# A change to a kernel

A Trainium2 kernel in raw Bass. Each change is traced through the code before it is run; then its result is given, and at the end why.

## The inputs

From the reference program:

~~~python
D_MODEL = 1024
BATCH = 1
SEQ = 128
DEPTH = 1
DEC_BATCH = 1
DEC_SEQ = 1024
PAST_LEN = 128
GRID_W = 64
D_MIX = D_MODEL
D_POOL = D_MIX // 2
POOL_WINDOWS = (2, 4, 8, 16)
POOL_GROUP = D_POOL // len(POOL_WINDOWS)
D_SSM = D_MIX - D_POOL
SSM_P = 16
SSM_G = D_SSM // SSM_P
SSM_N = 64
D_FF = 4 * D_MODEL
EPS = 1e-6
kernel_name = "hybrid_pool_s5_dit_prefix_step"
F32 = jnp.float32
_drawn_inputs = setup_inputs
def setup_inputs(seed: int = 0) -> dict:
    key = jax.random.key(seed)
    ks = iter(jax.random.split(key, 40))
    def nrm(shape, scale):
        return jax.random.normal(next(ks), shape, F32) * scale
    n_idx = jnp.arange(SSM_N, dtype=F32)
    return {
        "x_prompt": nrm((BATCH, SEQ, D_MODEL), 1.0),
        "x_sample": nrm((DEC_BATCH, DEC_SEQ, D_MODEL), 1.0),
        "state_ssm": nrm((DEC_BATCH, DEPTH, 2, SSM_G, SSM_N, 2), 0.3),
        "c": nrm((DEC_BATCH, D_MODEL), 1.0),
        "c_ctx": nrm((D_MODEL,), 1.0),
        "norm_mix": 1.0 + nrm((DEPTH, D_MODEL), 0.02),
        "norm_mlp": 1.0 + nrm((DEPTH, D_MODEL), 0.02),
        "w_ada": nrm((DEPTH, D_MODEL, 6 * D_MODEL), 0.5 * D_MODEL ** -0.5),
        "b_ada": nrm((DEPTH, 6 * D_MODEL), 0.02),
        "w_in": nrm((DEPTH, D_MODEL, D_MIX), D_MODEL ** -0.5),
        "w_out": nrm((DEPTH, D_MIX, D_MODEL), D_MIX ** -0.5),
        "pool_w": nrm((DEPTH, len(POOL_WINDOWS), POOL_GROUP, POOL_GROUP), POOL_GROUP ** -0.5),
        "pool_scale": 1.0 + nrm((DEPTH, D_POOL), 0.1),
        "ssm_a_re": -0.5 + nrm((DEPTH, 2, SSM_G, SSM_N), 0.01),
        "ssm_a_im": math.pi * n_idx + nrm((DEPTH, 2, SSM_G, SSM_N), 0.01),
        "ssm_log_dt": jax.random.uniform(next(ks), (DEPTH, 2, SSM_G), F32,
                                         math.log(1e-3), math.log(1e-1)),
        "ssm_b_re": nrm((DEPTH, 2, SSM_G, SSM_N, SSM_P), (0.5 / SSM_P) ** 0.5),
        "ssm_b_im": nrm((DEPTH, 2, SSM_G, SSM_N, SSM_P), (0.5 / SSM_P) ** 0.5),
        "ssm_c_re": nrm((DEPTH, 2, SSM_G, SSM_P, SSM_N), (0.5 / SSM_N) ** 0.5),
        "ssm_c_im": nrm((DEPTH, 2, SSM_G, SSM_P, SSM_N), (0.5 / SSM_N) ** 0.5),
        "ssm_d": nrm((DEPTH, SSM_G, SSM_P), 1.0),
        "ssm_w_glu": nrm((DEPTH, D_SSM, D_SSM), D_SSM ** -0.5),
        "w_mlp1": nrm((DEPTH, D_MODEL, D_FF), D_MODEL ** -0.5),
        "w_mlp2": nrm((DEPTH, D_FF, D_MODEL), D_FF ** -0.5),
        "norm_out": 1.0 + nrm((D_MODEL,), 0.02),
    }
def setup_inputs(seed=0):
    import zlib
    import numpy as np
    out = dict(_drawn_inputs(seed))
    spreads = {}
    factors = {'state_ssm': 4.738,
     'norm_mix': 3.119,
     'norm_mlp': 6.582,
     'pool_scale': 2.874,
     'ssm_a_re': 4.353,
     'ssm_c_re': 5.579,
     'ssm_c_im': 5.411,
     'norm_out': 2.856}
    for name, (base, spread) in spreads.items():
        noise = np.random.default_rng([zlib.crc32(name.encode()), seed]).standard_normal(out[name].shape)
        drawn = base * np.exp(spread * noise) if base else spread * noise
        out[name] = __import__('jax').numpy.asarray(drawn.astype(out[name].dtype))
    for name, factor in factors.items():
        out[name] = (out[name] * factor).astype(out[name].dtype)
    return out
~~~

## The kernel

This version passes the check below. Parts that the changes do not touch are left out, as marked.

~~~python
import concourse.bass as bass
from concourse import mybir
F32 = mybir.dt.float32
F32R = mybir.dt.float32r
ALU = mybir.AluOpType
ACT = mybir.ActivationFunctionType
P = 128
D = 1024
KB = D // P
LAT, CTX = 1024, 128
T = LAT + CTX
TT = T // P
TG = 384
NG = T // TG
L = 8
CL, CC = LAT // L, CTX // L
CH = CL + CC
NR, NK = 16, CH // 16
KL = CL // 16
G, N, SP = 32, 64, 16
Q = 2 * G
# ... lines 22 to 32 left out
GB = G // 2
# ... lines 34 to 45 left out
KBYTE = 1024
RESERVED = 16 * KBYTE + 128
def build(nc, x_prompt, x_sample, state_ssm, vectors, w_ada, b_ada, w_in, w_out, pool_w, ssm_a_re, ssm_a_im, ssm_log_dt, ssm_b_re, ssm_b_im, ssm_c_re, ssm_c_im, ssm_d,
          ssm_w_glu, w_mlp1, w_mlp2, norm_out, inv_count, y_prompt, y_sample, new_state):
    V, S, PE, GP = nc.vector, nc.scalar, nc.tensor, nc.gpsimd
    def at(name, shape, offset, dt=F32):
        return nc.alloc_sbuf_tensor_at(name, list(shape), dt, offset=offset)
    R_X, R_W, R_RAW, R_A, R_U, R_P, R_S, R_C = (RESERVED + k * 512 for k in (0, 144, 208, 240, 304, 340, 376, 395))
    XH = at("x_hi", [P, KB, T], R_X, F32R)
    XL = at("x_lo", [P, KB, T], R_X + 36 * KBYTE, F32R)
    WH = [at(f"w_hi{i}", [P, 1024], R_W + i * 8 * KBYTE, F32R) for i in range(4)]
    WL = [at(f"w_lo{i}", [P, 1024], R_W + i * 8 * KBYTE + 4 * KBYTE, F32R) for i in range(4)]
    RAW = [at(f"raw{i}", [P, 1024], R_RAW + i * 4 * KBYTE) for i in range(4)]
# ... lines 59 to 81 left out
    PT = [tiny(f"pow_tmp{i}", [P, 4, Q]) for i in range(2)]
    assert small[0] <= R_P
    B1 = at("b_bar", [P, Q, SP], R_C)
    PR = at("pow_re", [P, L + 1, Q], R_C + 4096)
    PI = at("pow_im", [P, L + 1, Q], R_C + 6400)
    ID = at("identity", [P, P], R_C + 8704)
    AQ = at("a8_im_signed", [P, Q], R_C + 9216)
    ADA = [at(f"ada_cols{i}", [P, 2, KB], R_C + 9728 + 64 * i) for i in range(4)]
    COL = at("vector_cols", [P, 36], R_C + 9984)
    CONST = at("constants", [P, 4], R_C + 10144)
    EPSB, CSG, ONE = CONST[:, 0:1], CONST[:, 1:2], CONST[0:1, 2:4]
    STATS = at("stats", [P, 3, TT], R_C + 10176)
    STAT = [STATS[:, i, :] for i in range(3)]
    H0S = at("first_states", [P, Q], R_C + 10304)
    PROJ = [at(f"proj{i}", [P, L, CH], R_U + 9216 + i * 4608) for i in range(2)]
    WB = [at("to_state_a", [P, 2, GB, P], R_A), at("to_state_b", [P, 2, GB, P], R_W + 16 * KBYTE)]
    U = [at(f"u_chunks{i}", [P, GB, CH], R_U + i * 9216) for i in range(2)]
    H = [at("states_a", [P, G, NR, NK], R_P), at("states_b", [P, G, NR, NK], R_X + 18 * KBYTE)]
    E = [at("block_sums_a", [P, G, NK], R_S + 7680), at("block_sums_b", [P, G, NK], R_X + 72448)]
    FIN = at("ctx_final", [P, Q], R_C + 9472)
# ... lines 102 to 109 stand in the diff
    TPQ = at("fold_pq", [P, 1152], R_S)
# ... lines 111 to 118 stand in the diff
    PAD0 = at("padded", [P, FLAT], R_X + 36 * KBYTE + 8960)
    CTXB = at("ctx_sums", [P, CTX], R_X + 36 * KBYTE + 14144)
    PWS = at("pool_w_sb", [P, 4, P], R_X + 36 * KBYTE + 15872)
    INV = at("inv_count_b", [P, T], R_S + 4608)
    ACC = at("acc", [P, TT, D], R_U)
    YR = at("y_rows", [P, 4, T], R_U)
    YH = at("y_hi", [P, 4, TG], R_A, F32R)
    YL = at("y_lo", [P, 4, TG], R_A + 6 * KBYTE, F32R)
    STO = at("state_out", [Q, N, 2], R_S + 9216)
# ... lines 128 to 134 left out
    FH = at("f_hi", [P, 2, T], R_A, F32R)
    FL = at("f_lo", [P, 2, T], R_A + 9 * KBYTE, F32R)
# ... lines 137 to 143 left out
    SQ = at("square_dump", [P, D], R_S)
    XT = [at("x_again0", [P, D], R_S + 4608), at("x_again1", [P, D], R_S)]
    BANK = [nc.alloc_psum_tensor(f"bank{i}", [P, 512], F32) for i in range(8)]
    def scratch(name, shape):
        return nc.dram_tensor(name, shape, F32, kind="Internal").ap()
    UD, YD = scratch("u_rows", (512, T)), scratch("ssm_rows", (512, T))
    GD = scratch("gates", (2, 2, D))
    names = ["raw0", "raw1", "raw2", "raw3", "ada_used", "w_hi", "w_split", "mm_act", "mm_dve", "ev_act",
             "ev_dve", "vec_in", "dtab_in", "b_in", "bias0_in", "xt0", "xt1", "xt2", "xt3", "xt4", "xt5", "xt6", "xt7", "xt8", "id_ready", "id_zero", "sgn_ready",
# ... lines 153 to 159 stand in the diff
             "mix_hi", "mix_pool", "mix_ready", "acc", "f_ready", "fin_mm", "fin_ready", "fin_out", "no_in",
             "w2_gated", "gated_ctx", "y_final", "out_w", "tabs", "ada0", "sqr"]
    sem = {n: nc.alloc_semaphore(n) for n in names}
# ... lines 163 to 166 left out
    loc_in = [s.loc_in0, s.loc_in1]
# ... lines 168 to 209 left out
    def rows(buf, r0, r1, shift=0):
# ... lines 211 to 232 left out
    def in_order(ap):
        return ap.rearrange("p (k r j) -> p k r j", r=NR, j=L)
    def u_dst(b, h, j):
        return U[b][j * SP:(j + 1) * SP, 8 * h:8 * h + 8, :]
# ... lines 237 to 242 stand in the diff
        n = WB_ORDER.index(k)
        return BANK[4 + n % 4] if n < 8 else BANK[5 + (n - 8) % 3]
    @block.sync
    def _(sp):
# ... lines 247 to 258 left out
        def load(n, dst, src):
            free(n)
            sp.dma_start(dst, src).then_inc(raw_in[n % 4], 16)
# ... lines 262 to 294 left out
        def store_y(b, h):
            sp.wait_ge(s.y_ev, 2 * (8 * b + 4 * (h + 1)))
            g0 = b * GB + 8 * h
# ... lines 298 to 301 left out
        def load_y(ks, g):
            q = (s.yr0, s.yr1, s.yr2)[g]
            for k in ks:
                dst = YR[:, k, :]
# ... lines 306 to 334 left out
        def load_mlp(i, f0, col):
            n = FIRST_MLP + i
            if i < 2:
                dst, src = RAW[n % 4][:].rearrange("p (k f) -> p k f", k=4), w1_v[:, 4 * i:4 * i + 4, col]
            else:
                dst, src = RAW[n % 4][:], w_mlp2[0, f0, :]
# ... lines 341 to 359 left out
    def _(gp):
        GP.memset(ID[:], 0.0).then_inc(s.id_zero, 1)
        gp.wait_ge(s.id_zero, 1)
        GP.affine_select(out=ID[:], in_=ID[:], compare_op=ALU.not_equal, fill=1.0, base=0, pattern=[[-1, P]],
                         channel_multiplier=1).then_inc(s.id_ready, 1)
        gp.wait_ge(s.id_ready, 1)
        GP.memset(SGN[0:N, :], -1.0).then_inc(s.sgn_ready, 1)
        gp.wait_ge(s.sgn_ready, 1)
        GP.memset(SGN[N:P, :], 1.0).then_inc(s.sgn_ready, 1)
        gp.wait_ge(s.sgn_ready, 2)
        GP.memset(ONE[:], 1.0).then_inc(s.sgn_ready, 1)
# ... lines 371 to 377 left out
        def power_chain():
            done = [0]
            def next_(ins):
                done[0] += 1
                ins.then_inc(s.chain, 1)
                gp.wait_ge(s.chain, done[0])
            gp.wait_ge(s.powers, 1)
            next_(GP.tensor_scalar(AQ[0:N, :], PI[0:N, L, :], 1.0, None, ALU.mult))
            next_(GP.tensor_scalar(AQ[N:P, :], PI[N:P, L, :], -1.0, None, ALU.mult))
            sr, si = (v.rearrange("p (d b g) -> p d b g", d=2, b=2) for v in (PR[:, L, :], AQ[:]))
            for i in range(6):
# ... lines 389 to 391 left out
                next_(GP.tensor_tensor(dr, sr, sr, ALU.mult))
                next_(GP.tensor_tensor(di, si, si, ALU.mult))
                next_(GP.tensor_tensor(dr, dr, di, ALU.subtract))
# ... lines 395 to 400 stand in the diff
            for j in range(1, L, 2):
                gp.dma_start(u_dst(b, h, j), u_src(b, h, j)).then_inc(u_gp[b][h], 16)
        for h in range(2):
            load_u(0, h)
        def skip_weights():
            gp.wait_ge(s.cx_h, 1)
            gp.dma_start(DD[:].rearrange("p g c -> p (g c)"), ssm_d[0].rearrange("g p -> (g p)").partition_broadcast(SP)).then_inc(s.dd_in, 16)
            gp.wait_ge(s.dd_in, 16)
            GP.tensor_tensor(DD[:], DD[:], ID[0:SP, 0:SP].unsqueeze(1).to_broadcast([SP, G, SP]), ALU.mult).then_inc(s.dd_ready, 1)
        gp.wait_ge(s.st_mm, 16)
        for dst, first, second in ((C1, ssm_c_re, ssm_c_im), (C2, ssm_c_im, ssm_c_re)):
            gp.dma_start(dst[0:N], first[:]).then_inc(s.cs_in, 16)
# ... lines 413 to 423 stand in the diff
                  .then_inc(loc_in[b], 16)
        def load_counts(gi):
            if gi:
                gp.wait_ge(s.inv_read, gi)
                gp.wait_ge(s.inv_in, 16 * gi)
            gp.dma_start(INV[:], inv_count[gi].partition_broadcast(P)).then_inc(s.inv_in, 16)
        for b in range(2):
# ... lines 431 to 442 stand in the diff
            if h:
                load_counts(1)
            gp.wait_ge(s.y_ev, 2 * (8 + 4 * (h + 1)))
            g0 = GB + 8 * h
            for j in range(1, L, 2):
                gp.dma_start(yd[:, g0:g0 + 8, j * CH:(j + 1) * CH], Y[1][j * SP:(j + 1) * SP, 8 * h:8 * h + 8, :])\
# ... lines 449 to 462 left out
        for t in range(TT):
# ... lines 464 to 467 left out
            for n in range(2):
                gp.wait_ge(s.gated, 2 * t + n + 1)
                half = slice(n * 512, n * 512 + 512)
                GP.tensor_tensor(ACC[:, t, half], ACC[:, t, half], XT[t % 2][:, half], ALU.add).then_inc(s.acc, 1)
# ... lines 472 to 484 left out
    def _(act):
        act.dma_start(LDT[:], ssm_log_dt[0].rearrange("d g -> (d g)").partition_broadcast(P)).then_inc(s.dtab_in, 16)
        for half in (slice(0, N), slice(N, P)):
# ... lines 488 to 492 left out
        for dst, first, second in ((BX, ssm_b_re, ssm_b_im), (BY, ssm_b_im, ssm_b_re)):
# ... lines 494 to 518 left out
        def round_hi(t, ht, base):
            act.wait_ge(s.aff_a, 4 * (base + t + 1))
            act.wait_ge(s.aff_d, 4 * (base + t + 1))
            S.activation(XH[:, :, t * P:(t + 1) * P], ht[t % len(ht)][:], ACT.Copy).then_inc(s.h_hi, 1)
        def split_hi(w, n):
            raw_landed(act, n)
            if w < N_IN:
                if w >= 2:
                    act.wait_ge(s.in_mm, IN_END[w - 2] + 1)
                elif w == 1:
                    act.wait_ge(s.tr, 4)
# ... lines 530 to 536 stand in the diff
                act.wait_ge(s.mm_act, A_STRAIGHT)
                if w > W_OUT1:
                    act.wait_ge(s.mix_pool, 3)
                    act.wait_ge(s.map_mm, 12)
            else:
                act.wait_ge(s.mm_dve, 18)
            S.activation(w_split_bufs(w)[0][:], RAW[n % 4][:], ACT.Copy).then_inc(s.w_hi, 1)
        act.wait_ge(s.tabs, 2)
        def first_row(part, hf):
# ... lines 546 to 549 left out
            for i in range(2):
                j = 2 * hf + i
                S.activation(ROW0[hf][:, 256 * i:256 * i + 256], BANK[part][32 * j:32 * j + 2, 0:256], ACT.Copy).then_inc(s.row_ready, 1)
# ... lines 553 to 569 left out
        def turned_wb(k):
            b, d, i = k // 8, k // 4 % 2, k % 4
            act.wait_ge(s.wbt_mm, WB_ORDER.index(k) + 1)
            S.activation(WB[b][:, d, 4 * i:4 * i + 4, :].rearrange("p q c -> p (q c)"), wb_bank(k)[:], ACT.Copy)\
             .then_inc(s.wb_ready, 1)
        def project(a):
            i, g = IN_SEQ[a]
            act.wait_ge(s.in_mm, a + 1)
# ... lines 578 to 580 left out
            if i < 4:
                if i >= 2:
                    act.wait_ge(uds[i - 2], 16)
                dst = PROJ[i % 2]
                by_pos = dst[:].rearrange("p j (r k) -> p j r k", r=NR)
                if g < 2:
                    S.activation(by_pos[:, 3 * g:3 * g + 3, :, 0:KL], lat_jrk(src), ACT.Copy).then_inc(s.in_ev, 1)
                else:
                    S.activation(by_pos[:, 6:8, :, 0:KL], lat_jrk(src[:, 0:256]), ACT.Copy).then_inc(s.in_part, 1)
                    S.activation(by_pos[:, :, :, KL], src[:, 256:384].rearrange("p (j c) -> p j c", c=CC), ACT.Copy).then_inc(s.in_ev, 1)
                    act.wait_ge(s.in_ev, a + 1)
                    act.wait_ge(s.in_part, i + 1)
                    act.dma_start(UD[i * P:(i + 1) * P, :].rearrange("p (j c) -> p j c", c=CH), dst[:]).then_inc(uds[i], 16)
            else:
                dst = POOL[:, i - 4, :]
                dl = dst[:, 0:LAT].rearrange("p (k r j) -> p j r k", j=L, r=NR)
                if g < 2:
                    S.activation(dl[:, 3 * g:3 * g + 3], lat_jrk(src), ACT.Copy).then_inc(s.in_ev, 1)
                else:
                    S.activation(dl[:, 6:8], lat_jrk(src[:, 0:256]), ACT.Copy).then_inc(s.in_part, 1)
                    S.activation(dst[:, LAT:T].rearrange("p (c j) -> p j c", j=L),
                                 src[:, 256:384].rearrange("p (j c) -> p j c", c=CC), ACT.Copy).then_inc(s.in_ev, 1)
        def states_out(i):
            b, d, g0 = i // 16, i // 4 % 2, 8 * (i // 8 % 2) + 2 * (i % 4)
            act.wait_ge(s.st_mm, i + 1)
            src = BANK[4 + i % 4 if b == 0 else i % 4][:, 0:2 * CH].rearrange("p (g r k) -> p g r k", g=2, r=NR)
            q = d * GB + g0
# ... lines 608 to 613 stand in the diff
        for a in range(NG * N_IN):
            i, g = IN_SEQ[a]
            project(a)
            for k in WB_AT.get(a, ()):
# ... lines 618 to 620 left out
            if a in STATES_AT:
                for p_ in range(8 * STATES_AT.index(a), 8 * STATES_AT.index(a) + 8):
                    if p_ == 12:
                        act.wait_ge(s.wbt, 8)
# ... lines 625 to 632 stand in the diff
                act.wait_ge(s.in_part, 8)
                act.wait_ge(s.in_ev, 24)
            else:
                act.wait_ge(s.pad_read, gi)
            S.activation(pad_rows, POOL[:, gi, 0:LAT].rearrange("p (r c) -> p r c", c=GW), ACT.Copy).then_inc(s.pad_act, 1)
            S.activation(pad_ctx, POOL[:, gi, LAT:T], ACT.Copy).then_inc(s.pad_act, 1)
        n_half = [0]
        def ada_row(part, hf):
# ... lines 641 to 644 left out
            if part == 2:
                act.wait_ge(s.in_mm, 24)
            elif part == 4:
                act.wait_ge(s.cx_h, 1)
            if n:
                act.wait_ge(s.gates_w if n in (1, 2, 7) else s.cols2, {1: 16, 2: 32, 7: 48}.get(n, n - 2))
            for i in range(2):
                S.activation(row[:, 256 * i:256 * i + 256], BANK[4 + part % 2][64 * hf + 32 * i:64 * hf + 32 * i + 2, 0:256], ACT.Copy)\
                 .then_inc(s.row2, 1)
            if part in (2, 5):
                act.wait_ge(s.row2, 2 * (n + 1))
                act.dma_start(GD[0 if part == 2 else 1, :, hf * 512:hf * 512 + 512], row).then_inc(s.gates_w, 16)
        def ada_col(part, hf):
            act.wait_ge(s.cols2, 2 * (part - 3) + hf + 1)
            cols = BANK[4 + part % 2][:, 256 + 8 * hf:264 + 8 * hf].rearrange("p (k a) -> p a k", a=2)
            S.activation(ADA[3 if part == 3 else 2][:, :, 4 * hf:4 * hf + 4], cols, ACT.Copy).then_inc(s.acts, 1)
# ... lines 661 to 668 stand in the diff
            act.wait_ge(s.y_mm, 8 * b + i + 1)
            src = BANK[i % 4][:, 0:2 * CH].rearrange("p (g r k) -> p g r k", g=2, r=NR)
            S.activation(Y[b][:, 2 * i:2 * i + 2, 0:CL].rearrange("p g (r k) -> p g r k", r=NR), src[:, :, :, 0:KL], ACT.Gelu_apprx_tanh)\
             .then_inc(s.y_ev, 1)
            S.activation(Y[b][:, 2 * i:2 * i + 2, CL:CH], src[:, :, :, KL], ACT.Gelu_apprx_tanh).then_inc(s.y_ev, 1)
        def map_bank(i):
            return BANK[(4, 5, 7)[i % 3]]
        def map_out(i):
            act.wait_ge(s.map_mm, NG * (i // NG + 1))
            gi, ((cols, ks), has_ctx) = i // NG, map_parts(i)
            by = COL[:, 32 + gi:33 + gi]
            S.activation(by_block(POOL[:, gi, :], ks), in_order(map_bank(i)[:, cols]), ACT.Copy, scale=by).then_inc(s.map_ev, 1)
# ... lines 681 to 683 left out
        def mix_hi(gi):
            act.wait_ge(s.pooled, 4)
            act.wait_ge(s.map_ev, map_evs(8))
            S.activation(XH[:, gi, :], POOL[:, gi, :], ACT.Copy).then_inc(s.mix_hi, 1)
        def map_hi(g):
            act.wait_ge(s.map_mm, 10 + g)
            (cols, ks), has_ctx = map_parts(g)
            S.activation(by_block(XH[:, 3, :], ks), in_order(map_bank(9 + g)[:, cols]), ACT.Copy, scale=COL[:, 35:36]).then_inc(s.mix_hi, 1)
# ... lines 692 to 711 left out
        y_out(0, 2)
        ada_col(4, 1)
        for i in range(3, 8):
# ... lines 715 to 731 stand in the diff
        act.wait_ge(yd_w[1], 16 * L // 2)
        act.wait_ge(yd_g[0], 16 * L // 2)
        yds = YD.rearrange("(k p) (j c) -> p k j c", p=P, c=CH)
        dst = YR[:, 2, :]
        for g in range(2):
            act.dma_start(lat_j3(dst[:, g * TG:(g + 1) * TG]), yds[:, 2, 3 * g:3 * g + 3, 0:CL]).then_inc(yk_in[g], 16)
        act.dma_start(lat_j3(dst[:, 2 * TG:LAT]), yds[:, 2, 6:8, 0:CL]).then_inc(yk_in[2], 16)
        act.dma_start(dst[:, LAT:T].rearrange("p (j c) -> p j c", c=CC), yds[:, 2, :, CL:CH]).then_inc(yk_in[2], 16)
        y_hi(slice(0, 2), lambda g: act.wait_ge((s.yr0, s.yr1, s.yr2)[g], 16 * (4 if g == 2 else 2)))
# ... lines 741 to 743 left out
        y_hi(slice(2, 3), lambda g: act.wait_ge(yk_in[g], 16 * (2 if g == 2 else 1)))
        y_hi(slice(3, 4), lambda g: act.wait_ge((s.yr0, s.yr1, s.yr2)[g], 16 * (6 if g == 2 else 3)))
# ... lines 746 to 757 left out
        for o_ in range(18):
            act.wait_ge(s.mm_dve, o_ + 1)
            S.activation(ACC[:, o_ // 2, (o_ % 2) * 512:(o_ % 2) * 512 + 512], BANK[o_ % 4][:], ACT.Copy).then_inc(s.part_ev, 1)
# ... lines 761 to 835 left out
    def _(dve):
# ... lines 837 to 841 left out
        tt, ts, stt = V.tensor_tensor, V.tensor_scalar, V.scalar_tensor_tensor
# ... lines 843 to 876 left out
        def to_state(n, tmp, ops=(0, 1, 2)):
            b, d, h = TABLES[n]
            gs = slice(b * GB + 8 * h, b * GB + 8 * h + 8)
            q0 = d * G + gs.start
# ... lines 881 to 895 left out
        def from_state(b, d, h):
            q0 = d * G + b * GB + 8 * h
# ... lines 898 to 936 left out
        for n in (1, 2, 4):
# ... lines 938 to 945 left out
            ins = tt(PI[:, hi, :], PI[:, hi, :], PT[1][:, 0:n, :], ALU.add)
# ... lines 947 to 980 left out
        def fold(b, level, q0, nq, src, dst):
            nr, nk = src.shape[2], src.shape[3]
            n = nq * nr * nk
            p_, q_ = (t_[:, 0:n].rearrange("p (q r k) -> p q r k", q=nq, r=nr) for t_ in (TP, TQ))
            if level == 0:
                o = q0 // GB * G + b * GB + q0 % GB
                ar, ai = PR[:, L, o:o + nq], AQ[:, o:o + nq]
            else:
                ar, ai = (t_[level - 1][:, b * G + q0:b * G + q0 + nq] for t_ in (AR_, AI_))
            ar, ai = (v.unsqueeze(2).unsqueeze(3).to_broadcast([P, nq, nr, nk]) for v in (ar, ai))
            tt(q_[0:N], src[N:P], ai[N:P], ALU.mult).then_inc(s.dve, 1)
            tt(q_[N:P], src[0:N], ai[0:N], ALU.mult).then_inc(s.dve, 1)
            tt(p_, src, ar, ALU.mult).then_inc(s.dve, 1)
            count[0] += 3
            dve.wait_ge(s.dve, count[0])
            tt(dst, dst, p_, ALU.add).then_inc(s.dve, 1)
            count[0] += 1
            dve.wait_ge(s.dve, count[0])
            return tt(dst, dst, q_, ALU.add)
        def scan(b, between):
            hb = H[b]
            step = [0]
            def up(level, q0, nq, src, dst):
                then(fold(b, level, q0, nq, hb[:, q0:q0 + nq, src, :], hb[:, q0:q0 + nq, dst, :]))
                between(step[0])
                step[0] += 1
            def edge(level, q0, nq, r):
                then(fold(b, level, q0, nq, hb[:, q0:q0 + nq, r:r + 1, :], E[b][:, q0:q0 + nq, :].unsqueeze(2)))
                between(step[0])
                step[0] += 1
            def across(level, d, src, dst):
                z = hb[:, d * GB:(d + 1) * GB, 0:1, :]
# ... lines 1013 to 1023 stand in the diff
            up(2, 0, G, slice(4, 5, 1), slice(8, 9, 1))
            edge(2, 0, G, 12)
            edge(3, 0, G, 8)
            ctx_end = E[b][:, :, KL:NK].rearrange("p (d g) k -> p d (g k)", d=2)
            then(V.tensor_copy(FIN[:].rearrange("p (d g) -> p d g", d=2)[:, :, b * GB:(b + 1) * GB], ctx_end))
            then(V.memset(hb[:, :, 0, KL:NK], 0.0))
            dve.wait_ge(s.st_in, 16)
            for d in range(2):
# ... lines 1032 to 1034 left out
                ins = V.tensor_copy(z[:, :, 1:KL], e[:, :, 0:KL - 1]) if d == 0 else V.tensor_copy(z[:, :, 0:KL - 1], e[:, :, 1:KL])
                if d == 0:
                    then(ins)
                else:
                    ins.then_inc(s.cx_h, 1)
                    dve.wait_ge(s.cx_h, b + 1)
            for i in range(3):
                w = 1 << i
                across(4 + i, 0, slice(0, KL - w), slice(w, KL))
                across(4 + i, 1, slice(w, KL), slice(0, KL - w))
# ... lines 1045 to 1059 stand in the diff
            if gi == 0:
                dve.wait_ge(s.rz_zero, 1)
                dve.wait_ge(s.y_mm, 8)
                dve.wait_ge(s.acts, 2)
            src = PAD0
            for st in range(gi + 1):
                back, ahead = halves(st)
                ext = w // 2 - (1 << st)
                if st < gi:
                    lo, hi = 8 - ext, FLAT_CTX + CTX + ext
                    ins = tt(PB[st % 2][:, lo:hi], src[:, lo - back:hi - back], src[:, lo + ahead:hi + ahead], ALU.add)
                else:
# ... lines 1072 to 1075 left out
                    ins = tt(CTXB[:], src[:, lo - back:hi - back], src[:, lo + ahead:hi + ahead], ALU.add)
                if st == 0:
                    ins.then_inc(s.pad_read, 1)
# ... lines 1079 to 1083 left out
            for st in range(gi + 1):
                back, ahead = halves(st)
                ext = w // 2 - (1 << st)
                dst = PB[st % 2]
# ... lines 1088 to 1093 left out
            tt(rows(src, 0, ROWS), rows(src, 0, ROWS), INV[:, 0:LAT].rearrange("p (r c) -> p r c", c=GW), ALU.mult).then_inc(s.inv_read, 1)
            dve.wait_ge(s.inv_read, gi + 1)
            then(tt(POOL[:, gi, LAT:T], CTXB[:], POOL[:, gi, LAT:T], ALU.subtract))
            tt(lat_in, rows(src, 0, ROWS), lat_in, ALU.subtract).then_inc(s.pooled, 1)
            dve.wait_ge(s.pooled, gi + 1)
        def gate_out(i):
# ... lines 1100 to 1102 left out
            tt(a, a, BANK[(18 + i) % 4][:], ALU.add).then_inc(s.ev_dve, 1)
# ... lines 1104 to 1118 left out
                w = 4 + SPLIT_AT.index(k)
                split_lo(w, FIRST_IN + w)
        dve.wait_ge(s.chain, 32)
# ... lines 1122 to 1136 stand in the diff
            for g in range(NG):
                dve.wait_ge(s.y_split_hi, NG * n + g + 1)
                hi, lo = (v[:, ks] for v in y_split(g))
                tt(lo, YR[:, ks, g * TG:(g + 1) * TG], hi.bitcast(F32), ALU.subtract).then_inc(s.y_split, 1)
        y_lo(0, slice(0, 2))
        pool_window(1)
        y_lo(1, slice(2, 3))
        y_lo(2, slice(3, 4))
# ... lines 1145 to 1169 left out
        for g in range(NG):
            (cols, ks), has_ctx = map_parts(g)
            bank = BANK[(4, 5, 7)[g]]
# ... lines 1173 to 1270 left out
    def _(pe):
        mm = PE.matmul
# ... lines 1273 to 1277 left out
        def ada_unit(part, k):
# ... lines 1279 to 1281 left out
            for j in range(4):
                last = mm(BANK[part][32 * j:32 * j + 2, 0:256], cv, RAW[n % 4][:, 256 * j:256 * j + 256], start=(k == 0), stop=False,
                          skip_group_check=True)
            last.then_inc(s.ada_used, 1)
        def first_turn(n):
            pe.wait_ge(s.row_ready, 2 * (n + 1))
            for i in range(4):
                last = PE.transpose(BANK[6 + n // 2][:, 64 + 8 * n + 2 * i:66 + 8 * n + 2 * i], ROW0[n % 2][:, i * P:(i + 1) * P], ID[0:2, 0:2])
            last.then_inc(s.ada_cols, 1)
        pe.wait_ge(s.silu_done, 1)
        for part in range(2):
# ... lines 1293 to 1300 left out
            for j in range(4):
                last = mm(BANK[part][32 * j:32 * j + 2, 0:256], ONE[:], BIAS0[:, part * D + 256 * j:part * D + 256 * j + 256],
# ... lines 1303 to 1306 left out
        def turn_tile(t, src, base):
# ... lines 1308 to 1311 left out
            for k in range(KB):
                last = PE.transpose(turn_banks(t)[k // 4][:, (k % 4) * P:(k % 4 + 1) * P], src[:, k * P:(k + 1) * P], ID[:])
            last.then_inc(s.tr, 1)
        def project(a, k0, k1):
# ... lines 1316 to 1327 left out
            for k in range(k0, k1):
                last = three(BANK[a % 4][:, 0:TG], (wh[:, k], wl[:, k]),
                             (XH[:, k, g * TG:(g + 1) * TG], XL[:, k, g * TG:(g + 1) * TG]), k == 0, k == KB - 1)
            if k1 == KB:
                last.then_inc(s.in_mm, 1)
# ... lines 1333 to 1338 left out
        def turn_wb(k):
            b, d, i = k // 8, k // 4 % 2, k % 4
            n = WB_ORDER.index(k)
            pe.wait_ge(s.wbt, TABLES.index((b, d, i // 2)) + 1)
# ... lines 1343 to 1345 left out
            if 4 <= n < 8:
                pe.wait_ge(s.wb_ready, n - 3)
            elif 8 <= n < 11:
                pe.wait_ge(s.st_act, 16)
            elif n >= 11:
                pe.wait_ge(s.wb_ready, n - 2)
            for q in range(4):
                last = PE.transpose(wb_bank(k)[:, q * P:(q + 1) * P], WB[b][:, d, 4 * i + q, :], ID[:])
            last.then_inc(s.wbt_mm, 1)
        def states(i):
            b, d, g0 = i // 16, i // 4 % 2, 8 * (i // 8 % 2) + 2 * (i % 4)
            if i % 16 == 0:
                pe.wait_ge(s.wb_ready, 8 * (b + 1))
            if i % 8 == 0:
                pe.wait_ge(u_in[b][i // 8 % 2], 16 * L // 2)
                pe.wait_ge(u_gp[b][i // 8 % 2], 16 * L // 2)
            if i == 16:
                pe.wait_ge(s.in_ev, 24)
            if 4 <= i < 16 or i >= 20:
# ... lines 1365 to 1372 stand in the diff
            raw_landed(pe, n)
            if k == 0:
                if part == 2:
                    pe.wait_ge(s.st_act, 16)
                elif part == 4:
                    pe.wait_ge(s.gates_w, 16 * 2)
                elif part == 5:
                    pe.wait_ge(s.acts, 2)
            cv = COL[:, 0:16].rearrange("p (a k) -> p a k", a=2)[:, :, k % KB]
            for j in range(4):
                o = BANK[4 + part % 2][32 * j:32 * j + 2, 0:256]
                if k < KB:
                    last = mm(o, cv, RAW[n % 4][:, 256 * j:256 * j + 256], start=(k == 0), stop=False, skip_group_check=True)
                else:
                    last = mm(o, ONE[:], RAW[n % 4][0:1, 256 * j:256 * j + 256], start=False, stop=True, skip_group_check=True)
            last.then_inc(s.ada_used, 1)
        for a in range(2, NG * N_IN):
            project(a, 0, KB)
            for k in WB_AT.get(a, ()):
                turn_wb(k)
            if a in STATES_AT:
                for p_ in range(8 * STATES_AT.index(a), 8 * STATES_AT.index(a) + 8):
# ... lines 1395 to 1402 stand in the diff
                o = 256 + 8 * hf + 2 * i
                r0 = 0 if part < 4 else 32
                last = PE.transpose(BANK[4 + part % 2][:, o:o + 2], ROW2[0 if part < 4 else 1][:, i * P:(i + 1) * P],
                                    ID[r0:r0 + 2, r0:r0 + 2])
            last.then_inc(s.cols2, 1)
        def kernel_quad(b, u):
            h, n = u // 2, u % 2
            if u == 0:
                pe.wait_ge(s.ca_ready, 4 * (b + 1))
                if b == 0:
                    pe.wait_ge(s.dd_ready, 1)
                    pe.wait_ge(s.c_ready, 2)
            if b and n == 0:
                pe.wait_ge(s.kk_ready, 4 * (h + 1))
# ... lines 1417 to 1425 left out
            for jj, gl, g in quad:
                mm(out(jj, 128, 240), B1[:, g, :], CA[b][:, 0, gl, 0:112], start=False, stop=True, skip_group_check=True)
            if n == 1:
                for jj in range(4):
                    o = BANK[6 + h][32 * jj:32 * jj + SP, 0:480].rearrange("p (n f) -> p n f", n=2)[:, :, 112:128]
                    g = b * GB + 8 * h + jj
                    last = mm(o, ID[0:SP, 0:SP], DD[:, g:g + 5:4, :], start=False, stop=True, skip_group_check=True)
                last.then_inc(s.kk_mm, 1)
# ... lines 1434 to 1444 stand in the diff
                mm(o, LOC[b][:, g, :], U[b][:, g, :], start=True, stop=False, skip_group_check=True)
                mm(o, CA[b][:, 0, g, :], H[b][:, g, :, :], start=False, stop=False, skip_group_check=True)
                last = mm(o, CA[b][:, 1, g, :], H[b][:, GB + g, NR - 1::-1, :], start=False, stop=True,
                          skip_group_check=True)
            last.then_inc(s.y_mm, 1)
        def channel_map(i):
            gi, g = i // NG, i % NG
            if i < 3:
                pe.wait_ge(s.acts, 4)
                pe.wait_ge(s.row2, 16)
                pe.wait_ge(s.kk_ready, 16)
            elif i < 6:
                pe.wait_ge(s.ev_act, 8)
            else:
                pe.wait_ge(s.map_ev, map_evs(i - 3))
# ... lines 1460 to 1467 stand in the diff
            ada_unit2(13 + i)
            if i >= 6:
                ada_turn(3, i - 6)
        for i in range(8):
            if i % 2 == 0:
                kernel_quad(1, i // 2)
            if i < 6:
                ada_unit2(21 + i)
        for i in range(8):
            y_pair(0, i)
            ada_unit2(27 + i)
# ... lines 1479 to 1486 stand in the diff
        pe.wait_ge(s.pw_in, 16)
        for i in range(3):
            channel_map(i)
        def out_block(o_, w0):
# ... lines 1491 to 1497 left out
            for r in range(N_HALF):
                k, (wh, wl) = (4 if o_ < 18 else 0) + r, w_split_bufs(w0 + r)
                last = three(BANK[o_ % 4][:], (XH[:, k, t * P:(t + 1) * P], XL[:, k, t * P:(t + 1) * P]),
                             (wh[:, n * 512:n * 512 + 512], wl[:, n * 512:n * 512 + 512]), r == 0, r == N_HALF - 1)
            last.then_inc(s.mm_dve, 1)
        pe.wait_ge(s.w_split, W_GLU + N_GLU)
        def glu_part(g, ks, n_split):
            pe.wait_ge(s.y_split, n_split)
            yh, yl = y_split(g)
            for m in range(4):
# ... lines 1508 to 1512 left out
                for k in ks:
                    wh, wl = (v[:].rearrange("p (k f) -> p k f", k=2)[:, k % 2, m * P:(m + 1) * P] for v in w_split_bufs(W_GLU + k // 2))
                    last = three(glu_bank(g, m)[:, 0:TG], (wh, wl), (yh[:, k], yl[:, k]), k == 0, k == 3)
                if ks[-1] == 3:
                    last.then_inc(s.mm_act, 1)
# ... lines 1518 to 1522 left out
        def hidden(ch, outs):
            for i in outs:
# ... lines 1525 to 1530 left out
                for k in range(KB):
                    wh, wl = (v[:].rearrange("p (k f) -> p k f", k=4)[:, k % 4, m * P:(m + 1) * P] for v in w_split_bufs(W1 + k // 4))
                    last = three(BANK[i % 4][:, 0:TG], (wh, wl), (XH[:, k, g * TG:(g + 1) * TG], XL[:, k, g * TG:(g + 1) * TG]),
                                 k == 0, k == KB - 1)
                last.then_inc(s.mm_act, 1)
        def back(ch):
            pe.wait_ge(s.w_split, ch * 4 + (W1 + 4))
            for i in range(18):
# ... lines 1539 to 1544 left out
                for r in range(2):
                    wh, wl = w_split_bufs(W1 + 2 + r)
                    last = three(BANK[(6 + i) % 4][:], (FH[:, r, t * P:(t + 1) * P], FL[:, r, t * P:(t + 1) * P]),
                                 (wh[:, n * 512:n * 512 + 512], wl[:, n * 512:n * 512 + 512]), r == 0, r == 1)
                last.then_inc(s.mm_dve, 1)
        def back_final():
            ch = NFC - 1
            pe.wait_ge(s.w_split, ch * 4 + (W1 + 4))
            for i in range(18):
# ... lines 1554 to 1561 left out
                for r in range(2):
                    wh, wl = w_split_bufs(W1 + (2 if t < L else 0) + r)
                    last = three(BANK[(6 + i) % 4][:], (FH[:, r, t * P:(t + 1) * P], FL[:, r, t * P:(t + 1) * P]),
# ... lines 1565 to 1609 left out
def _lay_out(given):
# ... lines 1611 to 1619 left out
    rows = [given[n].reshape(-1, P) for n in ("c", "c_ctx", "norm_mix", "norm_mlp", "pool_scale")]
# ... lines 1621 to 1649 left out
~~~

## The check

Each version is built for the chip and then run in the instruction-level simulator with its race detector on. The run must end, and the outputs must be finite and agree with the reference within bounds. A version can fail by a data race, a semaphore race, a deadlock, NaN or inf, wrong values, a read of memory that it has not written, or a refusal by the build. The simulator fills memory that was never written with NaN and refuses most reads of bytes that still belong to an earlier tile.

## Change 1, to the kernel above

~~~diff
--- before.py
+++ after.py
@@ -102,8 +102,8 @@
     CA = [at("from_state_a", [P, 2, GB, P], R_X), at("from_state_b", [P, 2, GB, P], R_W)]
     LOC = [at("local_a", [P, GB, P], R_X + 36 * KBYTE), at("local_b", [P, GB, P], R_X + 54 * KBYTE)]
     KKA = at("kernels_a", [SP, GB, 15, SP], R_W + 16 * KBYTE)
-    KK = [[KKA[:, 0:8], KKA[:, 8:16]],
-          [at(f"kernels_b{h}", [SP, 8, 15, SP], o)[:] for h, o in enumerate((R_X + 62 * KBYTE, R_X + 44 * KBYTE))]]
+    KKB = at("kernels_b", [SP, GB, 15, SP], R_W + 16 * KBYTE)
+    KK = [[t_[:, 0:8], t_[:, 8:16]] for t_ in (KKA, KKB)]
     Y = [at(f"y_chunks{i}", [P, GB, CH], R_U + i * 9216) for i in range(2)]
     C1 = at("c_signed", [P, Q, SP], R_A + 6 * KBYTE)
     C2 = at("c_turned", [P, Q, SP], R_A + 10 * KBYTE)
@@ -111,8 +111,11 @@
     TP, TQ = at("fold_p", [P, 576], R_S), at("fold_q", [P, 576], R_S + 2304)
     AR_, AI_ = ([at(f"a{8 << i}_{n}", [P, Q], R_S + 4608 + 512 * (i - 1) + 256 * k) for i in range(1, 7)]
                 for k, n in enumerate(("re", "im_signed")))
-    DD = at("d_diag", [SP, G, SP], R_S + 7680)
-    ROW2 = [at("ada_row2_0", [2, 512], R_X + 16 * KBYTE)[0:2, :], at("ada_row2_1", [34, 512], R_S + 7680)[32:34, :]]
+    DD = at("d_diag", [SP, G, SP], R_A)
+    ROW2 = [at("ada_row2_0", [2, 512], R_X + 16 * KBYTE)[0:2, :], at("ada_row2_1", [34, 512], R_A + 2048)[32:34, :]]
+    COEF = at("turn_coef", [P, 2, Q], R_S + 8832)
+    ID2 = at("half_identity", [P, N], R_S + 9344)
+    ROT = [[at(f"turn_{n}{d}", [P, GB, P], R_X + (o + 18 * d) * KBYTE) for d in range(2)] for n, o in (("a", 36), ("b", 44))]
     POOL = at("pool_in", [P, 4, T], R_A + 14336)
     PB = [at(f"sums{i}", [P, PADDED], R_X + 8960 * i) for i in range(2)]
     RZ = at("column_sums", [P, PADDED], R_X + 36 * KBYTE)
@@ -153,7 +156,7 @@
              "dve", "powers", "chain", "silu_done", "ada_mm", "row_ready", "ada_cols",
              "tab_dt", "tab_e", "tab_th", "tab_sin", "sq", "root", "xn", "tr", "aff_d", "aff_a", "h_hi", "h_lo",
              "st_in", "in_mm", "in_ev", "in_part", "ud_w0", "ud_w1", "ud_w2", "ud_w3", "u_in0", "u_in1", "u_in2", "u_in3", "u_gp0", "u_gp1", "u_gp2", "u_gp3",
-             "wbt", "wbt_mm", "wb_ready", "st_mm", "st_part", "st_act", "st_dve", "cs_in", "c_ready", "dd_in", "dd_ready",
+             "wbt", "wbt_mm", "wb_ready", "st_mm", "st_part", "st_act", "st_even", "pair_mm", "rot", "rows", "down_mm", "st_dve", "cs_in", "c_ready", "dd_in", "dd_ready",
              "pad_zero", "rz_zero", "pad_act", "pad_read", "inv_in", "inv_read", "pooled", "pw_in", "map_mm", "map_ev",
              "ca_ready", "kk_mm", "kk_ready", "loc_in0", "loc_in1", "filled", "cx_h", "y_mm", "y_ev", "yd_w0", "yd_w1", "yd_w2", "yd_g0", "yd_g1", "yk0", "yk1", "yk2", "yr0", "yr1", "yr2",
              "row2", "cols2", "gates_w", "acts", "part_ev", "gated", "xt_in0", "xt_in1", "xc_in", "root_inv", "gb_in", "y_split_hi", "y_split", "so", "so_hi",
@@ -237,6 +240,8 @@
     def u_src(b, h, j):
         i = 2 * b + h
         return UD[i * P:(i + 1) * P, j * CH:(j + 1) * CH].rearrange("(g p) t -> p g t", p=SP)
+    def down_bank(b, u):
+        return BANK[u % 4] if b == 0 else BANK[6 + u % 2]
     def glu_bank(g, m):
         return BANK[4 * (g % 2) + m]
     def wb_bank(k):
@@ -395,6 +400,11 @@
                 next_(GP.tensor_tensor(di, sr, si, ALU.mult))
                 next_(GP.tensor_scalar(di, di, 2.0, None, ALU.mult))
                 sr, si = AR_[i][:], AI_[i][:]
+            for p0, own, other in ((0, 0, 1), (N, 1, 0)):
+                half = slice(p0, p0 + N)
+                next_(GP.tensor_scalar(COEF[half, own, :], PR[half, L, :], 1.0, None, ALU.mult))
+                next_(GP.tensor_scalar(COEF[half, other, :], AQ[half, :], 1.0, None, ALU.mult))
+                next_(GP.tensor_scalar(ID2[half, :], ID[half, half], 1.0, None, ALU.mult))
         power_chain()
         def load_u(b, h):
             gp.wait_ge(uds[2 * b + h], 16)
@@ -413,11 +423,10 @@
             gp.dma_start(dst[N:P], second[:]).then_inc(s.cs_in, 16)
         for h in range(2):
             load_u(1, h)
-        gp.wait_ge(s.in_mm, 24)
-        gp.dma_start(PWS[:], pool_w[0].rearrange("i c d -> c i d")).then_inc(s.pw_in, 16)
         skip_weights()
         def turn_local(b, h):
             gp.wait_ge(s.kk_ready, 8 * b + 4 * (h + 1))
+            gp.wait_ge(s.down_mm, 8)
             kv = KK[b][h].rearrange("p g e c -> p g (e c)")
             for j in range(L):
                 gp.dma_start(LOC[b][j * SP:(j + 1) * SP, 8 * h:8 * h + 8, :], kv[:, :, (L - 1 - j) * SP:(L - 1 - j) * SP + P])\
@@ -431,12 +440,13 @@
             for h in range(2):
                 turn_local(b, h)
         gp.wait_ge(s.loc_in1, 16 * 2 * L)
+        gp.wait_ge(s.down_mm, 16)
         GP.memset(PAD0[:], 0.0).then_inc(s.pad_zero, 1)
+        gp.dma_start(PWS[:], pool_w[0].rearrange("i c d -> c i d")).then_inc(s.pw_in, 16)
         gp.wait_ge(s.y_mm, 8)
         GP.memset(RZ[:], 0.0).then_inc(s.rz_zero, 1)
-        gp.wait_ge(s.filled, 5)
+        gp.wait_ge(s.filled, 9)
         gp.wait_ge(s.kk_ready, 16)
-        gp.wait_ge(s.gates_w, 16 * 4)
         load_counts(0)
         yd = YD.rearrange("(g p) t -> p g t", p=SP)
         for h in range(2):
@@ -530,7 +540,7 @@
             elif w < W_OUT2:
                 act.wait_ge(s.y_mm, 8)
             elif w < W_OUT2 + 2:
-                act.wait_ge(s.loc_in0, 16 * 2 * L)
+                act.wait_ge(s.loc_in1, 16 * 2 * L)
             elif w < W_OUT1:
                 act.wait_ge(s.y_mm, 16)
             elif w < W1:
@@ -608,6 +618,20 @@
             body, edge = (src[:, :, 0:NR - 1, :], src[:, :, NR - 1, :]) if d == 0 else (src[:, :, NR - 1:0:-1, :], src[:, :, 0, :])
             S.activation(H[b][:, q:q + 2, 1:NR, :], body, ACT.Copy).then_inc(s.st_part, 1)
             S.activation(E[b][:, q:q + 2, :], edge, ACT.Copy).then_inc(s.st_act, 1)
+        def even_out(i):
+            d, g0 = i // 4 % 2, 8 * (i // 8 % 2) + 2 * (i % 4)
+            act.wait_ge(s.st_mm, i + 1)
+            src = BANK[i % 4][:, 0:2 * CH].rearrange("p (g r k) -> p g r k", g=2, r=NR)
+            q = d * GB + g0
+            S.activation(H[1][:, q:q + 2, 1:NR:2, :], src[:, :, 0:NR:2, :] if d == 0 else src[:, :, NR - 1::-2, :], ACT.Copy).then_inc(s.st_even, 1)
+        def odd_out(i):
+            d, g0 = i // 4 % 2, 8 * (i // 8 % 2) + 2 * (i % 4)
+            act.wait_ge(s.pair_mm, i - 15)
+            src = BANK[i % 4][:, 0:2 * CH].rearrange("p (g r k) -> p g r k", g=2, r=NR)
+            q = d * GB + g0
+            body, edge = (src[:, :, 1:NR - 1:2, :], src[:, :, NR - 1, :]) if d == 0 else (src[:, :, NR - 2:0:-2, :], src[:, :, 0, :])
+            S.activation(H[1][:, q:q + 2, 2:NR:2, :], body, ACT.Copy).then_inc(s.st_part, 1)
+            S.activation(E[1][:, q:q + 2, :], edge, ACT.Copy).then_inc(s.st_act, 1)
         def sign_c(t, by):
             act.wait_ge(s.cs_in, 64)
             S.activation(t[:], t[:], ACT.Copy, scale=by).then_inc(s.c_ready, 1)
@@ -625,8 +649,11 @@
                     states_out(p_)
             if a in C_AT:
                 sign_c(*((C1, CSG[:]), (C2, -1.0))[C_AT.index(a)])
-        for p_ in range(16, 32):
-            states_out(p_)
+        for p_ in range(16, 34):
+            if p_ < 32:
+                even_out(p_)
+            if p_ >= 18:
+                odd_out(p_ - 2)
         def pad(gi):
             if gi == 0:
                 act.wait_ge(s.pad_zero, 1)
@@ -661,8 +688,8 @@
         def kernels_out(b, i):
             h, jj = i // 4, i % 4
             act.wait_ge(s.kk_mm, 2 * b + h + 1)
-            if b == 1 and jj == 0:
-                act.wait_ge(s.in_mm, 24)
+            if b == 1:
+                act.wait_ge(s.loc_in0, 16 * 2 * L)
             S.activation(KK[b][h][:, jj:8:4].rearrange("p n e c -> p n (e c)"),
                          BANK[6 + h][32 * jj:32 * jj + SP, 0:480].rearrange("p (n f) -> p n f", n=2), ACT.Copy).then_inc(s.kk_ready, 1)
         def y_out(b, i):
@@ -715,17 +742,19 @@
             y_out(0, i)
         for hf in range(2):
             ada_row(5, hf)
-        pad(0)
         for w in range(N_GLU):
             split_hi(W_GLU + w, FIRST_GLU + w)
         for w in range(2):
             split_hi(W_OUT2 + w, FIRST_OUT2 + w)
         for i in range(8):
             y_out(1, i)
+            if i == 1:
+                pad(0)
         def y_hi(ks, landed):
             act.wait_ge(s.cx_h, 2)
             act.wait_ge(s.y_mm, 16)
             act.wait_ge(s.loc_in1, 16 * 2 * L)
+            act.wait_ge(s.gates_w, 16 * 4)
             for g in range(NG):
                 landed(g)
                 S.activation(y_split(g)[0][:, ks], YR[:, ks, g * TG:(g + 1) * TG], ACT.Copy).then_inc(s.y_split_hi, 1)
@@ -1013,11 +1042,14 @@
                 then(fold(b, level, d * GB, GB, z[:, :, :, src], z[:, :, :, dst]))
                 between(step[0])
                 step[0] += 1
-            for n, q0 in enumerate((0, GB, 8, GB + 8)):
-                dve.wait_ge(s.st_act, 16 * b + 4 * (n + 1))
-                up(0, q0, 8, slice(1, 14, 2), slice(2, 15, 2))
-            for d in range(2):
-                edge(0, d * GB, GB, 15)
+            if b == 0:
+                for n, q0 in enumerate((0, GB, 8, GB + 8)):
+                    dve.wait_ge(s.st_act, 4 * (n + 1))
+                    up(0, q0, 8, slice(1, 14, 2), slice(2, 15, 2))
+                for d in range(2):
+                    edge(0, d * GB, GB, 15)
+            else:
+                dve.wait_ge(s.st_act, 32)
             for d in range(2):
                 up(1, d * GB, GB, slice(2, 11, 4), slice(4, 13, 4))
             edge(1, 0, G, 14)
@@ -1045,15 +1077,21 @@
             up(3, 0, G, slice(0, 1, 1), slice(8, 9, 1))
             up(2, 0, G, slice(0, 9, 8), slice(4, 13, 8))
             for d in range(2):
-                up(1, d * GB, GB, slice(0, 13, 4), slice(2, 15, 4))
-            for h in range(2):
-                for d in range(2):
-                    q0 = d * GB + 8 * h
-                    ins = fold(b, 0, q0, 8, hb[:, q0:q0 + 8, 0:15:2, :], hb[:, q0:q0 + 8, 1:16:2, :])
-                    ins.then_inc(s.filled, 1)
-                    dve.wait_ge(s.filled, 4 * b + 2 * h + d + 1)
-                    between(step[0])
-                    step[0] += 1
+                q0 = d * GB
+                ins = fold(b, 1, q0, GB, hb[:, q0:q0 + GB, 0:13:4, :], hb[:, q0:q0 + GB, 2:15:4, :])
+                ins.then_inc(s.rows, 1)
+                dve.wait_ge(s.rows, 2 * b + d + 1)
+        def turn(b, h, d):
+            q0 = d * G + b * GB + 8 * h
+            shape = [P, 8, 2, N]
+            by = COEF[:, :, q0:q0 + 8].rearrange("k a q -> k q a").unsqueeze(3).to_broadcast(shape)
+            ones = ID2[:].unsqueeze(1).unsqueeze(2).to_broadcast(shape)
+            tt(ROT[b][d][:, 8 * h:8 * h + 8, :].rearrange("k q (a n) -> k q a n", a=2), ones, by, ALU.mult).then_inc(s.rot, 1)
+        def add_down(b, u):
+            q0 = u // 2 % 2 * GB + 8 * (u // 4) + 4 * (u % 2)
+            dve.wait_ge(s.down_mm, 8 * b + u + 1)
+            dst = H[b][:, q0:q0 + 4, 1:NR:2, :]
+            tt(dst, dst, down_bank(b, u)[:, 0:2 * CH].rearrange("p (q r k) -> p q r k", q=4, k=NK), ALU.add).then_inc(s.filled, 1)
         def pool_window(gi):
             w = 2 << gi
             dve.wait_ge(s.pad_act, 2 * (gi + 1))
@@ -1122,15 +1160,25 @@
         scan(0, beside_first)
         dve.wait_ge(s.c_ready, 2)
         dve.wait_ge(s.in_mm, 24)
+        dve.wait_ge(s.chain, 38)
+        for b in (1, 0):
+            for h in range(2):
+                for d in range(2):
+                    turn(b, h, d)
         for b in range(2):
             for d in range(2):
                 for h in range(2):
                     from_state(b, d, h)
+                    k = 4 * b + 2 * d + h
+                    if k in (3, 4):
+                        for u in range(4 * (k - 3), 4 * (k - 2)):
+                            add_down(0, u)
         scan(1, lambda k: None)
+        for u in range(8):
+            add_down(1, u)
         for w in range(N_GLU):
             split_lo(W_GLU + w, FIRST_GLU + w)
         pool_window(0)
-        dve.wait_ge(s.gates_w, 16 * 4)
         dve.wait_ge(s.fin_mm, 1)
         V.tensor_copy(STO[:], BANK[6][0:Q, 0:P].rearrange("q (r n) -> q n r", r=2)).then_inc(s.fin_ready, 1)
         def y_lo(n, ks):
@@ -1365,8 +1413,32 @@
                 pe.wait_ge(s.st_act, i - 3)
             bank = BANK[4 + i % 4 if b == 0 else i % 4]
             for n in range(2):
-                last = mm(bank[:, n * CH:(n + 1) * CH], WB[b][:, d, g0 + n, :], U[b][:, g0 + n, :], start=True, stop=True)
+                last = mm(bank[:, n * CH:(n + 1) * CH], WB[b][:, d, g0 + n, :], U[b][:, g0 + n, :], start=(n == 0 or b == 0), stop=(b == 0),
+                          skip_group_check=True)
             last.then_inc(s.st_mm, 1)
+        def pair_sums(i):
+            d, g0 = i // 4 % 2, 8 * (i // 8 % 2) + 2 * (i % 4)
+            pe.wait_ge(s.rot, i % 16 // 4 + 1)
+            pe.wait_ge(s.st_even, i - 15)
+            out = BANK[i % 4][:, 0:2 * CH].rearrange("p (g r k) -> p g r k", g=2, r=NR)
+            for n in range(2):
+                src = H[1][:, d * GB + g0 + n, :, :]
+                o, src = (out[:, n, 1:NR:2, :], src[:, 1:NR:2, :]) if d == 0 else (out[:, n, 0:NR:2, :], src[:, NR - 1::-2, :])
+                last = mm(o, ROT[1][d][:, g0 + n, :], src, start=False, stop=True, skip_group_check=True)
+            last.then_inc(s.pair_mm, 1)
+        def down(b, u):
+            d, g0 = u // 2 % 2, 8 * (u // 4) + 4 * (u % 2)
+            if b == 0:
+                pe.wait_ge(s.rot, 4 + u // 2 + 1)
+            pe.wait_ge(s.rows, 2 * b + d + 1)
+            if b == 0:
+                pe.wait_ge(*((s.st_act, 32) if u < 4 else (s.filled, u - 3)))
+            else:
+                pe.wait_ge(*((s.kk_ready, 16) if u < 2 else (s.filled, 8 + u - 1)))
+            for n in range(4):
+                last = mm(down_bank(b, u)[:, n * NK * 8:(n + 1) * NK * 8], ROT[b][d][:, g0 + n, :],
+                          H[b][:, d * GB + g0 + n, 0:NR:2, :], start=True, stop=True)
+            last.then_inc(s.down_mm, 1)
         def ada_unit2(u):
             part, k = 2 + u // (KB + 1), u % (KB + 1)
             n = FIRST_ADA2 + u
@@ -1395,8 +1467,17 @@
                     states(p_)
             if a in ADA_AT:
                 ada_unit2(ADA_AT[a])
-        for p_ in range(16, 32):
-            states(p_)
+        for p_ in range(16, 34):
+            if p_ < 32:
+                states(p_)
+            if p_ >= 18:
+                pair_sums(p_ - 2)
+            if p_ in (17, 20, 23, 26, 29):
+                ada_unit2(6 + (p_ - 17) // 3)
+        for u in range(8):
+            down(0, u)
+            if u in (2, 5):
+                ada_unit2(11 + u // 3)
         def ada_turn(part, hf):
             pe.wait_ge(s.row2, 4 * (part - 2) + 2 * (hf + 1))
             for i in range(4):
@@ -1434,11 +1515,9 @@
         def y_pair(b, i):
             if i == 0:
                 pe.wait_ge(loc_in[b], 16 * 2 * L)
-            pe.wait_ge(s.filled, 4 * b + 2 * (i // 4) + 2)
+            pe.wait_ge(s.filled, 8 if b == 0 else 12 + 4 * (i // 4))
             if b or i >= 4:
                 pe.wait_ge(s.y_ev, 2 * (8 * b + i - 3))
-            else:
-                pe.wait_ge(s.st_act, 32)
             for n in range(2):
                 g = 2 * i + n
                 o = BANK[i % 4][:, n * CH:(n + 1) * CH]
@@ -1460,8 +1539,6 @@
             pe.wait_ge(s.pooled, gi + 1)
             out = BANK[(4, 5, 7)[i % 3]]
             mm(out[:, 0:TG], PWS[:, gi, :], POOL[:, gi, g * TG:(g + 1) * TG], start=True, stop=True).then_inc(s.map_mm, 1)
-        for u in range(6, 13):
-            ada_unit2(u)
         for i in range(8):
             if i % 2 == 0:
                 kernel_quad(0, i // 2)
@@ -1479,8 +1556,13 @@
             if i in (0, 2):
                 ada_turn(4, i // 2)
         ada_unit2(35)
+        for u in range(6):
+            down(1, u)
         for i in range(8):
             y_pair(1, i)
+            if i == 0:
+                for u in range(6, 8):
+                    down(1, u)
         pe.wait_ge(s.cx_h, 2)
         pe.wait_ge(s.kk_ready, 16)
         PE.transpose(BANK[6][0:Q, 0:P], FIN[:], ID[:]).then_inc(s.fin_mm, 1)
~~~

### Trace

1. Hunks, in order.
 - KKB joins KKA's bytes at R_W+16K.
 - DD and ROW2[1] move to R_A and R_A+2K. COEF and ID2 appear at R_S+8832 and R_S+9344. ROT appears at R_X+36/54K ("a") and 44/62K ("b").
 - Semaphores st_even, pair_mm, rot, rows and down_mm are added, and `down_bank` is new.
 - GP: six more chain ops, the PWS load moves, `turn_local` waits down_mm 8, PAD0 waits down_mm 16, INV waits filled 9 and drops gates_w.
 - ACT: W_OUT2 waits loc_in1, `even_out`/`odd_out` replace `states_out` for b=1, kernels_out(1) waits loc_in0, pad(0) moves, y_hi gains gates_w 64.
 - DVE: scan loses its level-0 work for b=1 and the final fill for both; `turn` and `add_down` are new; a gates_w wait goes.
 - PE: `pair_sums` and `down` are new, ada units 6–12 are spread, and the y_pair waits change.

2. Sizes: CH=144, NK=9, NR=16, GB=16. ROT is 8 KiB each: a0 36–44K, b0 44–52K, a1 54–62K, b1 62–70K. E[1] starts at 72448 bytes (70.75K), so it is clear. H[1] covers 18–36K. ROT lies on XL, whose readers are the projections; `dve.wait_ge(s.in_mm, 24)` precedes the turns.

3. LOC[0] (36–44K) covers ROT a0, and LOC[1] (54–62K) covers a1. Those are ROT[0], read only by down(0,·). `gp.wait_ge(s.down_mm, 8)` covers all eight. PAD0 (45824 up to CTXB at 51008) and PWS (52736–54784) touch ROT[1][0] (45056–53248); both follow down_mm 16. PWS ends before LOC[1] at 55296. RZ follows the same wait and y_mm 8, after LOC[0]'s readers.

4. COEF takes 512 bytes, 8832–9344, right behind E[0] (7680+1152=8832). ID2 ends at 9600, below R_C at 9728. INV (4608–9216) clips COEF, but filled 9 means add_down(1,0) ran, after every turn and all of scan(1). STO (9216–9728) is written by DVE later still. Early occupants of these bytes, if any, stand in omitted lines.

5. DD at R_A lies in WB[0]. GP passes `st_mm, 16` before `skip_weights`, so WB[0]'s matmul reads are done. ROW2[1] (R_A+2048, 2 KiB) ends at 4096, below C1 at 6144; its part-4 write waits cx_h 1, which follows st_act 16. YH then covers both: y_hi waits y_mm 16 (past PE's DD reads and turns) and gates_w 64 (past the DMA reads). The removed gates_w waits guarded the old R_S place, now vacant.

6. KKA/KKB on WB[1]: kernels_out(0) follows kk_mm, which PE reaches after states(31), and MATMULs complete in order. KKB writes wait loc_in0 256, the full 16 for each of 16 DMAs. The W_OUT2 splits move to loc_in1, which closes KKB's reads.

7. Coefficients: the chain was 2+6·5=32 and is now 38, matching `s.chain, 38`. ROT[k,q,a·64+n]=ID2[k,n]·COEF[k,a,q]. The lower half gives re·PR to re and +PI·re to im; the upper half gives PR·im to im and −PI·im to re. That matches `fold`. Index d·G+b·GB+8h equals its `o`. The rot numbers: b=1 turns are 1–4 in order (h,d), and i=16,20,24,28 ask 1,2,3,4; down(0) u=0,2,4,6 asks 5,6,7,8.

8. PSUM bits in states(b=1): n=0 has start, clearing the bank; n=1 has none. Would n=1 add to stale data? Its columns are clear, so it overwrites, as the Trainium skill's PSUM page says for a matmul without first_mm. pair_sums then adds on set bits. For d=0, chunks 1,3..15 gain ROT times H rows 1,3..15 (chunks 0,2..14); odd_out sends 1..13 to rows 2..14 and 15 to E. For d=1, source rows 15,13..1 meet output chunks 0,2..14, and odd_out takes 14..2 with 0 as edge. Both equal the removed level-0 folds.

9. Handshake: pair_sums(16) at p=18 waits st_even 1; odd_out(16) waits pair_mm 1. states(20) reuses bank 0 and waits st_act 17, which is odd_out(16). ACT issues that after even_out(18), needing only st_mm 19, already issued at p=18. Last trip: p=33 runs pair_sums(31), st_even 16. No engine pair overlaps on one bank.

10. down(0,0) waits st_act 32, so banks 0–3 are read out. It writes 4·72=288 columns. A start on n=1 clears only bits, not n=0's data. down(0,4) waits filled 1, the reader of bank 0. add_down(0,0..3) sits after k=3 and 4..7 after k=4; PE reaches down needing only turns and ACT output, so no cycle is visible. from_state's own waits are left out.

11. down(1,u): banks 6/7, u<2 wait kk_ready 16; u=2 waits filled 9 (add_down(1,0)), u=7 waits filled 14. y_pair(1,0) asks filled 12: add_down u=0..3, which is h=0 in both directions. Later y_pairs from i=4 ask 16, so bank 6 is read before FIN's transpose. Odd-row adds and even-row down reads are disjoint.

12. Could PAD0's wait hang? pad(0) runs after y_out(1,1), needing y_mm 10. PE issues down(1,6..7) between y_pair(1,0) and y_pair(1,1), and DVE does all add_downs before any pad wait. PAD0 can then proceed. kernels_out(1) on ACT waits loc_in0, needing down_mm 8 and kk_ready 8, both earlier on PE and ACT.

13. Ada units: p=17,20,23,26,29 give 6–10; u=2,5 give 11,12; then 13 onward. Unit 9 opens bank 5 at p=26; states(16) already waited wb_ready 16. RAW loads on the sync queue are partly omitted, but consumption order is unchanged.

14. `between` loses calls in scan(0). Steps: 4+2+2+1+3=12, six across, two more, so 0–19 remain where 0–25 stood. `SPLIT_AT` is left out and unchanged; a step above 19 would lose a split. No printed line shows one.

15. No printed line yields a fault. The riskiest access is the accumulate in `pair_sums` over a bank ACT has just read, closed by `pe.wait_ge(s.st_even, i - 15)` and the bits set by states. The remaining doubt is in the omitted SPLIT_AT and sync queue. The forecast is a pass.

Verdict before the run: it passes the check (chance of passing: 77 in 100).

### Result

The version passed the check. It also gave the right result on a Trainium2 chip.

## Why change 1 passed

A near version failed with a data race:

~~~text
RaceCondition: Single-core race (core 0)
WRITE(turn_b0_165) without proper synchronization with prior op WRITE(pool_w_sb_173) that updates pw_in to 16, but this WRITE only waited on pw_in >= 0. The prior op is SDMA packets on SWDGE queue 0 (qPoolDynamic) engines 0,1,2,3,4,5,6,7,8,9,10,11,12,13,14,15 (#29 on engine 0).
Prior Instruction I-629 :  PL DMACopy wait:S[in_mm]>=24 out=[dt.float32@pool_w_sb_173_set:[[512, 128], [128, 4], [1, 128]]] in=[dt.float32@in_pool_w_set:[[128, 128], [16384, 4], [1, 128]]] queue=qPoolDynamic mode=Copy oob_is_err=True cce_op=AluOpType.bypass single_packet=False ant_dge_precooked=False  update:S[pw_in]+=16
[cut]
~~~

From that version to this one:

~~~diff
--- before.py
+++ after.py
@@ -424,6 +424,4 @@
         for h in range(2):
             load_u(1, h)
-        gp.wait_ge(s.in_mm, 24)
-        gp.dma_start(PWS[:], pool_w[0].rearrange("i c d -> c i d")).then_inc(s.pw_in, 16)
         skip_weights()
         def turn_local(b, h):
@@ -445,4 +443,5 @@
         gp.wait_ge(s.down_mm, 16)
         GP.memset(PAD0[:], 0.0).then_inc(s.pad_zero, 1)
+        gp.dma_start(PWS[:], pool_w[0].rearrange("i c d -> c i d")).then_inc(s.pw_in, 16)
         gp.wait_ge(s.y_mm, 8)
         GP.memset(RZ[:], 0.0).then_inc(s.rz_zero, 1)
~~~

The place where it could most easily break is `PWS`. It occupies R_X+52736 to 54784, and `turn_b0` (`ROT[1][0]`) occupies R_X+45056 to 53248. They share 512 bytes, which are group 15 of the turn matrix.

In the near version GP issued the `PWS` load after only `gp.wait_ge(s.in_mm, 24)`. DVE starts its `turn` calls after the same `in_mm` count plus `chain` 38, and it never waits on `pw_in`. The message names this pair: a write of `turn_b0_165` that waited on `pw_in >= 0` against the DMA write of `pool_w_sb_173`. The writing call is likely `turn(1, 1, 0)`, which fills groups 8 to 15.

Here the load stands behind `gp.wait_ge(s.down_mm, 16)`. Count 16 needs all of `down(0,·)` and `down(1,·)`. `down(1,·)` is the last reader of `ROT[1]`, after `pair_sums` on the same queue, and each MATMUL increment follows completion in program order, as the Trainium skill's TensorE page states. The `rot` waits put the turn writes before those reads. PE still waits `pw_in` 16 before `channel_map`, so the later load is also seen.

The deciding rule comes from the message and the code: a DMA write into reused bytes must be ordered against the engines that write and read them, as by a wait before the DMA for the last earlier use of the bytes, or by a wait of the later writer for the last reader of the DMA's data.

The trace in hindsight. The forecast was right. Step 3 decided it: it places `PWS` over `ROT[1][0]` and closes the overlap with `down_mm` 16, though step 15 names `pair_sums` as the riskier access. One remark is false. Step 5 says "the old R_S place, now vacant"; that range, R_S+7680 to 9728, holds `E[0]` up to 8832, `COEF` up to 9344 and `ID2` up to 9600. Only `ROW2[1]` and `DD` left it, so the dropped `gates_w` waits are still unneeded there. Step 10's "needing only turns and ACT output" is too narrow: `down(0, u)` also waits on `s.rows`, which DVE raises in `scan(0)` before the turns, so its conclusion of no cycle stands. The other counts hold on recounting. Steps 4, 10, 13 and 14 left doubts on omitted lines: earlier occupants, `from_state` waits, the sync queue and `SPLIT_AT`. The pass shows that none of them fails the check.

To carry over. When a change lays a new buffer over reused SBUF, list every DMA that writes those bytes, including loads left where they were, and check that each waits for the new buffer's last reader or that the new writer waits for the last reader of the DMA's data; a wait for the DMA's semaphore alone would end the race here but let the turn matrix overwrite `PWS` before `channel_map` reads it.
